# A change to a kernel

A Trainium2 kernel in raw Bass. Each change is traced through the code before it is run; then its result is given, and at the end why.

## The inputs

From the reference program:

~~~python
D_MODEL = 1024
BATCH = 1
SEQ = 256
DEPTH = 2
HEAD_DIM = 64
ROT_DIM = HEAD_DIM // 4
ROPE_THETA = 500000.0
EPS = 1e-6
Q_BLOCK = 128
A_HEADS = 4
IDX_HEADS = 8
IDX_DIM = 64
INDEX_TOPK = 256
B_HEADS = 4
MOBA_BLOCK = 256
MOBA_TOPK = 3
MOBA_Q_CHUNK = 16
C_HEADS = 4
C_VDIM = 2 * HEAD_DIM
D_FF = 2816
WIDTH_A = A_HEADS * HEAD_DIM
WIDTH_B = B_HEADS * HEAD_DIM
WIDTH_C = C_HEADS * C_VDIM
MIX_WIDTH = WIDTH_A + WIDTH_B + WIDTH_C
IN_SPLITS = (A_HEADS * HEAD_DIM, HEAD_DIM, HEAD_DIM, IDX_HEADS * IDX_DIM, IDX_DIM, IDX_HEADS,
             B_HEADS * HEAD_DIM, B_HEADS * HEAD_DIM, B_HEADS * HEAD_DIM,
             C_HEADS * 2 * HEAD_DIM, C_HEADS * 2 * HEAD_DIM, C_HEADS * C_VDIM,
             D_MODEL, D_MODEL, D_MODEL)
IN_WIDTH = sum(IN_SPLITS)
GDN_HEADS = 8
GDN_DK = 128
GDN_DV = 128
GDN_CONV = 4
CHUNK = 64
CNV_CH = 1024
CNV_K = 31
W_Q = GDN_HEADS * GDN_DK
W_K = GDN_HEADS * GDN_DK
W_V = GDN_HEADS * GDN_DV
W_Z = GDN_HEADS * GDN_DV
W_BETA = GDN_HEADS
def setup_inputs(seed=0):
    out = dict(first_inputs(seed))
    for name, value in second_inputs(seed + 1).items():
        if name != "x":
            out[name + "_2"] = value
    return out
def setup_inputs(seed=0):
    import zlib
    import numpy as np
    out = dict(_drawn_inputs(seed))
    spreads = {}
    factors = {'ffn1_norm_pre_2': 3.247,
     'ffn1_norm_post_2': 4.784,
     'mix_norm_post_2': 3.25,
     'gdn_norm_w_2': 11.846,
     'cnv_pw1_b_2': 4.087,
     'cnv_ln_g_2': 9.733,
     'cnv_ln_b_2': 4.214,
     'ffn2_norm_pre_2': 4.865,
     'ffn2_norm_post_2': 20.233,
     'cnv_b_o_2': 7.399}
    for name, (base, spread) in spreads.items():
        noise = np.random.default_rng([zlib.crc32(name.encode()), seed]).standard_normal(out[name].shape)
        drawn = base * np.exp(spread * noise) if base else spread * noise
        out[name] = __import__('jax').numpy.asarray(drawn.astype(out[name].dtype))
    for name, factor in factors.items():
        out[name] = (out[name] * factor).astype(out[name].dtype)
    return out
~~~

## The kernel

This version passes the check below. Parts that the changes do not touch are left out, as marked.

~~~python
import math
from contextlib import ExitStack
import numpy as np
import concourse.bass as bass
from concourse import mybir
F32 = mybir.dt.float32
F32R = mybir.dt.float32r
I32 = mybir.dt.int32
ALU = mybir.AluOpType
ACT = mybir.ActivationFunctionType
AX = mybir.AxisListType
P = 128
D = 1024
KB = D // P
S = 256
# ... lines 16 to 24 left out
HD = 64
# ... lines 26 to 56 left out
PART_WIDTHS = {FFN_TILES + 4 * i + m: 2 * n for i, (_, _, n) in enumerate(MIX1_TILES[:N_PROJ]) for m in range(4) if n < 512}
BANK_OF = {"VC": 0, "SA": 2, "QI": 0, "VB": 2, "BB": 0, "QC": 2, "KC": 0}
TURNED = ("SA", "QI", "BB", "QC", "KC")
NORMED = {"SA": 320, "BB": 512, "QC": 512, "KC": 512}
HEAD_TYPES = {"SA": ((0, 4, 0), (4, 5, 1), (6, 7, None)), "QI": ((0, 8, None),), "BB": ((0, 4, 2), (4, 8, 3)),
              "QC": ((0, 8, 4),), "KC": ((0, 8, 5),)}
HEADS_OUT = {"SA": ((6, 2, 0), (1, 1, 1), (0, 1, None)), "QI": ((2, 4, None),), "BB": ((8, 2, 2), (10, 2, 3)),
             "QC": ((12, 4, 4),), "KC": ((16, 4, 5),)}
MIX2_TILES = ([(f"GLU_{n}{i}", c + 512 * i, 512) for i in range(2) for n, c in (("G", M_GLU + D), ("A", M_GLU))]
              + [(f"QKV{i}", M_QKV + 512 * i, 512) for i in range(6)]
# ... lines 67 to 72 stand in the diff
    def __init__(self, sem, plan, name, env, once=False):
        self.sem, self.names, self.env, self.count, self.once = sem, [], env, 0, once
        self.plan = plan.setdefault(name, [])
    def did(self, event):
        if event not in self.names:
            self.names.append(event)
        assert not self.plan or self.plan[self.count % len(self.plan)] == event, event
        self.count += 1
        return 1
    def at(self, event, lay=None):
# ... lines 83 to 87 left out
class Tiles:
# ... lines 89 to 94 left out
    def turn(self, i=0):
        return self.quads + self.it + ((self.k + i) // SLOTS + 1)
    def landed(self):
        return self.turn() * 32
# ... lines 99 to 109 left out
def program(nc, a, out, plan):
# ... lines 111 to 114 left out
    with ExitStack() as ctx:
        def sb(name, shape, dt=F32):
            return ctx.enter_context(nc.sbuf_tensor(name, [P] + shape, dt))[:]
        def sem(name):
            return ctx.enter_context(nc.semaphore(name))
# ... lines 120 to 143 left out
        ident = sb("ident", [P])
# ... lines 145 to 159 left out
        PS = ctx.enter_context(nc.psum_tensor("PS", [P, 8, 512], F32))
# ... lines 161 to 189 left out
        def bank(b, at=0, to=512):
            return PS[:, b, at:to]
# ... lines 192 to 259 left out
        def load_parts(sp, t, parts):
            hold(sp, "sync", lo[t.slot()], t.turn())
# ... lines 262 to 264 left out
        def load_tile(sp, t, part):
            dst = slot(t.slot())
            if len(part.shape) == 3:
                dst = dst.rearrange("p (k n) -> p k n", n=part.shape[2])[:, 0:part.shape[1], :]
            h = part.shape[1] // 2
            load_parts(sp, t, [(dst[:, 0:h], part[:, 0:h]), (dst[:, h:2 * h], part[:, h:2 * h])])
# ... lines 271 to 309 left out
        def _(sp):
            load_x(sp, 0)
            for lay in range(LAYERS):
                t = Tiles(lay * (T1 // SLOTS))
                for half in range(2):
                    if half == 1:
# ... lines 316 to 318 left out
                        for key, blocks in (("w_branch", (2, 3, 0, 1, 4, 5, 6, 7)), ("w_out", range(KB))):
                            for c in blocks:
                                load_tile(sp, t, a[key][lay][c * P:(c + 1) * P, :])
                    load_ffn(sp, t, kmajor(a["ffn_w_gate"][lay, half]), kmajor(a["ffn_w_up"][lay, half]),
                             a["ffn_w_down"][lay, half])
                assert t.k == T1
            if BLOCKS > 1:
                for lay in range(LAYERS):
                    t = Tiles(lay * (T2 // SLOTS) + LAYERS * (T1 // SLOTS))
                    for half in range(2):
                        if half == 1:
                            w = kmajor(a["mix_w_in_2"][lay])
                            for n_, (name, c, n) in enumerate(MIX2_TILES):
# ... lines 332 to 337 left out
                        w = kmajor(a[f"ffn{half + 1}_w_in_2"][lay])
                        load_ffn(sp, t, w[:, :, 0:DFF], w[:, :, DFF:2 * DFF], a[f"ffn{half + 1}_w_out_2"][lay],
                                 lambda: (load_post(sp, stage2(lay, 2 * half), lay, f"ffn{half + 1}_norm_post_2"),
                                          load_ba(sp, lay) if half == 0 else None))
# ... lines 342 to 389 left out
        m1, alc, atc, Tc, Uc = ([quarter(n, c, i) for c in range(QT)] for n, i in (
            ("gbm", 0), ("al", 0), ("al", 1), ("T", 0), ("T", 1)))
        m1n = [m1[c].rearrange("p h n -> p (h n)")[:, 0:P].rearrange("p (h n) -> p h n", h=4) for c in range(QT)]
        half = [slice(b * HD, (b + 1) * HD) for b in range(2)]
# ... lines 394 to 411 left out
        def high(e, t, n=1):
            for _ in range(n):
# ... lines 414 to 417 left out
                act_(dst, src, ACT.Copy).then_inc(hi_ready, 1)
                t.k += 1
        def low(e, t, n=1, engine=None):
            for _ in range(n):
                e.wait_ge(hi_ready, t.number() + 1)
                dst, src = part_views(t, wl)
                (engine or v_).tensor_tensor(dst, src, part_views(t, wh)[0], ALU.subtract).then_inc(lo[t.slot()], 1)
                t.k += 1
        def low_ready(pe, t, i=0):
            pe.wait_ge(lo[t.slot(i)], t.turn(i) + 1)
        def lower(ap, l):
            w = 1 << l
            return ap.rearrange("p (i y) -> p i y", y=2 * w)[:, :, 0:w]
# ... lines 431 to 451 left out
        mm = nc.tensor.matmul
        act_ = nc.scalar.activation
        v_ = nc.vector
        def pe_down(pe, t, b0, tiles, rhs, ready, sig, middle=None, halves=False):
            tr, name = sig
            def part(i, c, ms, frees):
# ... lines 458 to 486 left out
        def pe_down_tok(pe, t, tiles, lhs, ready, sig, by_half=False, between=lambda: None, inner=lambda: None):
            tr, name = sig
            def part(i, c, q, frees, hs=(0, 1)):
# ... lines 490 to 541 left out
        def pe_ffn(pe, t, ff, s, tag, first_at, by_half=False, between=lambda: None, down_at=None, inner=lambda: None):
            def turn(c):
                for q in range(QT):
                    pe.wait_ge(ff[2].sem, ff[2].at(f"{tag}.h{c}.{q}"))
                if c >= 2:
                    pe.wait_ge(ff[2].sem, ff[2].at(f"{tag}.hl{c - 2}"))
                for j in range(2):
                    for q in range(QT):
                        o = j * S + q * P
                        ins = nc.tensor.transpose(bank(4 + c % 2, o, o + P), act2[:, c % 2, q, j * P:(j + 1) * P], ident[:])
                ins.then_inc(ff[0].sem, ff[0].did(f"{tag}.ht{c}"))
# ... lines 553 to 571 left out
            for c in range(1, CHUNKS):
                if c >= 3:
                    pe.wait_ge(ff[2].sem, ff[2].at(f"{tag}.h{c - 3}.1"))
                for kp in range(4):
# ... lines 576 to 586 left out
                    if kp == 0:
                        turn(c - 1)
# ... lines 589 to 591 left out
            def ready(c):
                if c == 1:
                    turn(CHUNKS - 1)
# ... lines 595 to 599 left out
        def pe_mix1(pe, t, tr, so, s, lay):
# ... lines 601 to 630 left out
            def turn(name):
                c = TURNED.index(name)
                if name != "QI":
                    pe.wait_ge(tr[2].sem, tr[2].at("y." + name))
                if name in ("SA", "QI"):
                    pe.wait_ge(tr[1].sem, tr[1].at("cp.KI" if name == "SA" else "cp.QI"))
                if c:
                    pe.wait_ge(tr[1].sem, tr[1].at("hd." + TURNED[c - 1]))
                for i in range(4):
                    for q in range(QT):
                        o = i % 2 * S + q * P
                        ins = nc.tensor.transpose(bank(4 + i // 2, o, o + P), ybuf[:, c % 2, q, i * P:(i + 1) * P], ident[:])
                ins.then_inc(tr[0].sem, tr[0].did("t." + name))
            def index(j):
# ... lines 645 to 650 left out
                for i_, pair_ in enumerate(zip(even, odd)):
                    for p_, h in enumerate(pair_):
                        r = slice(p_ * HD, (p_ + 1) * HD)
                        ins = mm(bank(6 + p_, i_ * nk, (i_ + 1) * nk),
                                 heads[r, 2 + h // 2, q * P:(q + 1) * P], heads[r, 0, 0:nk], start=True, stop=True)
                ins.then_inc(tr[0].sem, tr[0].did(f"index{j + 1}"))
            def after(name, m):
                if (name, m) == ("QI", 2):
                    turn("SA")
                elif (name, m) == ("VB", 2):
                    turn("QI")
# ... lines 662 to 665 left out
                elif (name, m) == ("QC", 2):
                    turn("BB")
                elif (name, m) == ("KC", 0):
                    index(4)
                elif (name, m) == ("KC", 2):
                    turn("QC")
# ... lines 672 to 710 left out
            for j in range(len(UNITS) + 2):
                if j < len(UNITS):
# ... lines 713 to 718 left out
                    for m in (0, 2, 1, 3):
                        qb, kb, half = maps[gr][m]
                        r = slice(half * HD, (half + 1) * HD)
                        o = (m % 2) * nk
                        ins = mm(bank((6 if j == 0 else 4) + half, o, o + nk), heads[r, qb, q * P:(q + 1) * P],
                                 heads[r, kb, 0:nk], start=True, stop=True)
                    ins.then_inc(so[0].sem, so[0].did(f"s{j}"))
                if j == 0:
                    gate(lambda: turn("KC"))
                else:
                    gate()
                if 1 <= j <= len(UNITS):
# ... lines 731 to 737 left out
                    for m in range(nm):
                        for kb in range(q + 1):
                            i = m * (q + 1) + kb
                            ins = nc.tensor.transpose(bank(6 + i // 4, (i % 4) * P, (i % 4 + 1) * P),
                                                      src[:, m, kb, :], ident[:])
                    ins.then_inc(so[0].sem, so[0].did(f"t{u}"))
                if j == len(UNITS):
                    for i in range(2):
                        pe.wait_ge(so[1].sem, so[1].at(f"sqc{i}"))
                        mm(bank(4 + i), ones[:], sqp(i), start=True,
                           stop=True).then_inc(so[0].sem, so[0].did(f"ssc{i}"))
                if j >= 2:
# ... lines 750 to 759 left out
                    for m, kb in order:
# ... lines 761 to 769 left out
                        ins = mm(PS[r, gi % 2, o:o + P], v, pt[:, m, kb, :], start=(kb == 0), stop=(kb == q),
# ... lines 771 to 800 left out
        dl = second["delta"]
        cv = second["conv"]
        def pe_beta_decay(pe, s):
            pe.wait_ge(m2[2].sem, m2[2].at("ba.l"))
            for k in range(KB):
                pe.wait_ge(xl_made, part_of(s, 1, k))
                w = [z[:, k].rearrange("p i n -> p (i n)") for z in (ba_h, ba_l)]
                _, ins = three(PS[0:40, 4, 0:S], w, xblk(k), k == 0, k == KB - 1)
# ... lines 809 to 821 left out
        def pe_mix2(pe, t, s):
# ... lines 823 to 827 left out
            def tokens():
                for j, ev in ((0, "gsum1"), (1, "beta")):
                    pe.wait_ge(m2[2].sem, m2[2].at(ev))
                    for c in range(QT):
                        src = lg[AROWS, 3, c * P:(c + 1) * P] if j == 0 else ab[0:8, 1, c * P:(c + 1) * P]
                        at = AROWS if j == 0 else slice(0, 8)
                        ins = nc.tensor.transpose(bank(4 + j, 8 * c, 8 * c + 8), src, ident[at, at])
                ins.then_inc(m2[0].sem, m2[0].did("tok"))
            def sums(j):
# ... lines 837 to 842 left out
                mm(bank(4), ones, sqp(2 * (n % 2) + j % 2), start=True, stop=True).then_inc(
# ... lines 844 to 874 left out
        def pe_delta(pe, t):
# ... lines 876 to 880 left out
                name, m = FILL[fills[0] // 4], fills[0] % 4
                fills[0] += 1
                if m == 0:
                    prev = "QKV5" if name == FILL[0] else FILL[FILL.index(name) - 1]
                    pe.wait_ge(m2[1].sem, m2[1].at("cp." + prev))
                pe_tile2(pe, t, name, m, 0)
            def four(b, f):
# ... lines 888 to 893 stand in the diff
                        ins = mm(PS[r, 3 + 2 * c, h * HD:(h + 1) * HD], src[c][r, h, :], ident[r, r], start=True, stop=True)
                did(ins, f"{g}.tr{l}.{c}")
            for g in range(2):
                q_, k_, v_h = (lambda h, c, o_=o_: heads[:, o_ + 4 * g + h, c * P:(c + 1) * P] for o_ in (0, 8, 16))
                for c in range(QT):
                    X, Y = 2 + 2 * c, 3 + 2 * c
                    tk = slice(c * P, (c + 1) * P)
# ... lines 901 to 913 left out
                    for h in range(4):
                        at = slice(h * P, (h + 1) * P)
                        i = 4 * g + h
                        ins = mm(bank(X)[:, at], ident[AROWS, 32 + i:33 + i].to_broadcast([8, P]), lg[AROWS, 3, tk], start=True, stop=True)
                        if h == 3:
                            did(ins, f"{g}.gb.{c}")
                        ins = mm(bank(Y)[:, at], ident[0:8, i:i + 1].to_broadcast([8, P]), ab[0:8, 1, tk], start=True, stop=True)
                    did(ins, f"{g}.bb.{c}")
                fill()
                for c in range(QT):
# ... lines 924 to 928 left out
                    did(four(2 + 2 * c, lambda h, o: mm(o, k_(h, c), k_(h, c), start=True, stop=True)), f"{g}.kk.{c}")
                fill()
                for c in range(QT):
                    wv(f"{g}.at0.{c}")
                    did(four(2 + 2 * c, lambda h, o: mm(o, k_(h, c), q_(h, c), start=True, stop=True)), f"{g}.qk.{c}")
                    wv(f"{g}.at.{c}")
                    did(four(3 + 2 * c, lambda h, o: nc.tensor.transpose(o, k_(h, c), ident)), f"{g}.kt.{c}")
                fill()
                pe.wait_ge(m2[1].sem, m2[1].at(f"silu{4 + g}"))
                for c in range(QT):
                    wv(f"{g}.qkt.{c}")
                    did(four(2 + 2 * c, lambda h, o: nc.tensor.transpose(o, v_h(h, c), ident)), f"{g}.vt.{c}")
                    wv(f"{g}.kx.{c}")
                    wv(f"{g}.U0.{c}")
                    turn(0, c, Uc)
                fill()
                for l in range(1, 6):
                    for c in range(QT):
                        pe.wait_ge(dl[3].sem, dl[3].at(f"{g}.al{l}.{c}"))
                        if l == 1:
                            wa(f"{g}.T0.{c}")
                            wv(f"{g}.vx.{c}")
# ... lines 951 to 970 stand in the diff
                lo_, up = half
                for c in range(QT):
                    wv(f"{g}.T5.{c}")
                    for h in range(4):
                        ins = mm(PS[up, 2 + 2 * c, h * HD:(h + 1) * HD], DU["at", c][lo_, h, up], Tc[c][lo_, h, :],
                                 start=True, stop=True)
                    did(ins, f"{g}.m6.{c}")
                    turn(5, c, Tc)
                fill()
                for c in range(QT):
                    wa(f"{g}.mc6.{c}")
                    wa(f"{g}.U5.{c}")
                    for h in range(4):
                        ins = mm(PS[lo_, 2 + 2 * c, S + h * HD:S + (h + 1) * HD], m1[c][up, h, :], DU["U", c][up, h, up],
                                 start=True, stop=True)
                    did(ins, f"{g}.pu6.{c}")
                for c in range(QT):
                    U = DU["U", c]
                    wv(f"{g}.U6.{c}")
                    did(four(2 + 2 * c, lambda h, o: mm(o, U[:, h, :], DU["vx", c][:, h, :], start=True, stop=True)), f"{g}.u.{c}")
                did(four(5, lambda h, o: mm(o, DU["kx", 1][:, h, :], DU["U", 1][:, h, :], start=True, stop=True)), f"{g}.w")
# ... lines 992 to 996 left out
                did(four(3, lambda h, o: mm(o, DU["kx", 0][:, h, :], DU["u", 0][:, h, :], start=True, stop=True)), f"{g}.s")
                did(four(2, lambda h, o: mm(o, DU["u", 0][:, h, :], DU["qkt", 0][:, h, :], start=True, stop=True)), f"{g}.o.0")
                wa(f"{g}.wc")
                wa(f"{g}.sc")
                did(four(4, lambda h, o: mm(o, wT[:, h, :], st[:, h, :], start=True, stop=True)), f"{g}.ws")
# ... lines 1002 to 1004 left out
                def both(h, o):
                    mm(o, st[:, h, :], qd[:, h, :], start=True, stop=False)
                    return mm(o, DU["u", 1][:, h, :], DU["qkt", 1][:, h, :], start=False, stop=True)
# ... lines 1008 to 1013 left out
            for i in range(4):
                wa(f"osq{i}")
                did(mm(bank(NORM_BANKS[i]), ones, sqp(i), start=True, stop=True), f"os{i}")
            fill()
            fill()
        def pe_setup(pe):
# ... lines 1020 to 1022 left out
            for k in range(KB):
                ins = nc.tensor.transpose(bank(1, k * ROWS1, (k + 1) * ROWS1), rows[0:ROWS1, k * P:(k + 1) * P],
                                          ident[0:ROWS1, 0:ROWS1])
# ... lines 1026 to 1029 left out
            nc.tensor.transpose(bank(3, 0, SMALL), srow[0:SMALL, :], ident[0:SMALL, 0:SMALL]).then_inc(
                pro_pe.sem, pro_pe.did("small"))
            pe_idle(ones, 4, P)
        def pe_setup2(pe, c):
            if c == 10:
                pe.wait_ge(params2_in, N_PARAM2)
                for b in range(2):
                    for k in range(4):
                        ins = nc.tensor.transpose(bank(6 + b, k * ROWS2, (k + 1) * ROWS2),
                                                  rows[0:ROWS2, (4 * b + k) * P:(4 * b + k + 1) * P],
                                                  ident[0:ROWS2, 0:ROWS2])
                    if b == 0:
                        ins = nc.tensor.transpose(bank(6, 4 * ROWS2, 4 * ROWS2 + LAYERS), srow[0:LAYERS, :],
                                                  ident[0:LAYERS, 0:LAYERS])
# ... lines 1044 to 1072 left out
        def act_rstd(e, tr, tag, src, scale, eps, n, i=0, ready=None, name=None):
# ... lines 1074 to 1079 left out
        def act_parts(e, tr, dst, src, made, name):
            for b in range(4):
                e.wait_ge(*made(b))
                act_(blk2(dst, b), blk2(src, b), ACT.Copy).then_inc(tr[1].sem, tr[1].did(f"{name}{b}"))
# ... lines 1084 to 1089 left out
        def act_root(e, tr, lay, made, tag, col, n=1, bias=None):
# ... lines 1091 to 1099 left out
        def act_post(e, tr, lay, tag, q, made, scale=1.0):
# ... lines 1101 to 1103 left out
            act_sum(e, tr, f"{tag}.ss{q}", 2 + q, PS[:, 2 * q:2 * q + 2, :].rearrange("p b n -> p (b n)"),
# ... lines 1105 to 1120 left out
        def act_mix_in(e, t, tr, s, gain, post=None):
# ... lines 1122 to 1137 left out
            else:
# ... lines 1139 to 1145 left out
                for b in (2, 3):
                    act_(tok(sqt, b), tok(x, b), ACT.Copy, scale=rs[:, 1:2]).then_inc(xn_made, 1)
            act_xh(e, s, 1, range(KB), gain)
        def act_ffn(e, t, ff, tr, s, tag, gain, post=None, midway=lambda: None, more=1, chunk=lambda c: None):
            if s == 0:
# ... lines 1151 to 1159 left out
                act_(small[:], bank(3, 0, SMALL), ACT.Copy).then_inc(pro_act.sem, pro_act.did("small"))
# ... lines 1161 to 1190 left out
            def turned(c):
                e.wait_ge(ff[0].sem, ff[0].at(f"{tag}.ht{c}"))
                act_(hh[:, 2 * c * S:(2 * c + 2) * S], bank(4 + c % 2), ACT.Copy).then_inc(
# ... lines 1194 to 1205 left out
        def act_mix1(e, t, tr, so):
            def made(name):
                e.wait_ge(tr[0].sem, tr[0].at("p." + name))
                return PS[:, BANK_OF[name]:BANK_OF[name] + 2, :]
# ... lines 1210 to 1218 left out
            def take(name):
                e.wait_ge(tr[0].sem, tr[0].at("t." + name))
                at = 0
                for to, n, r in HEADS_OUT[name]:
                    src = PS[:, 4:6, :].rearrange("p b n -> p (b n)")[:, at:at + n * S]
                    dst = heads[:, to:to + n, :].rearrange("p b s -> p (b s)")
                    if r is None:
                        ins = act_(dst, src, ACT.Copy)
# ... lines 1227 to 1236 left out
            act_(vc, made("VC"), ACT.Copy).then_inc(tr[1].sem, tr[1].did("cp.VC"))
# ... lines 1238 to 1240 left out
            act_(va, sa[:, :, 320:384], ACT.Copy).then_inc(tr[1].sem, tr[1].did("cp.VA"))
            act_(wi, sa[:, :, 448:456], ACT.Copy, scale=float((8 * 64) ** -0.5)).then_inc(tr[1].sem, tr[1].did("cp.WI"))
            high(e, t, 1)
            e.wait_ge(tr[2].sem, tr[2].at("r.SA"))
            act_(ybuf[:, 0, :, 384:512].rearrange("p t (i d) -> p t i d", i=2),
                 sa[:, :, 384:448].unsqueeze(2).to_broadcast([P, QT, 2, HD]), ACT.Copy).then_inc(
# ... lines 1247 to 1253 left out
            act_(ybuf[:, 1], made("QI"), ACT.Copy).then_inc(tr[1].sem, tr[1].did("cp.QI"))
# ... lines 1255 to 1257 left out
            act_(vb, made("VB")[:, :, 0:256], ACT.Copy).then_inc(tr[1].sem, tr[1].did("cp.VB"))
# ... lines 1259 to 1284 left out
            for j in range(len(UNITS) + 2):
# ... lines 1286 to 1296 left out
                if 1 <= j <= len(UNITS):
# ... lines 1298 to 1301 left out
                    src = PS[:, 6:8, :].rearrange("p b n -> p (b n)")
                    act_(ptb[:, u % 2, 0:n], src[:, 0:n], ACT.Copy).then_inc(so[1].sem, so[1].did(f"pt{u}"))
                if j >= 2:
# ... lines 1305 to 1308 left out
                    act_(oT1[:, b0:b0 + 2, q * P:(q + 1) * P], pair((u // 2) % 2)[:, :, q * P:(q + 1) * P],
                         ACT.Copy).then_inc(so[1].sem, so[1].did(f"o{u}"))
# ... lines 1311 to 1314 left out
                    if gr == "B" and q == 1:
                        e.wait_ge(so[1].sem, so[1].at(f"o{u}"))
                        act_(blk2(oh, 1), blk2(oT1, 1), ACT.Copy).then_inc(so[1].sem, so[1].did("oh1"))
# ... lines 1318 to 1320 left out
            act_(blk2(oh, 0), blk2(oT1, 0), ACT.Copy).then_inc(so[1].sem, so[1].did("oh0"))
# ... lines 1322 to 1327 left out
            for i in range(2):
                e.wait_ge(so[2].sem, so[2].at(f"nc{i}"))
                act_(blk2(oh, 2 + i), blk2(oT1, 2 + i), ACT.Copy).then_inc(so[1].sem, so[1].did(f"oh{2 + i}"))
            high(e, t, 4)
            for b in range(4):
                e.wait_ge(tr[2].sem, tr[2].at(f"mc{b}"))
                act_(blk2(xh, b), bank(4 + b), ACT.Copy).then_inc(tr[1].sem, tr[1].did(f"mh{b}"))
                high(e, t, 1)
            high(e, t, 8 - AHEAD - 2)
        def both_banks(b):
            return PS[:, b:b + 2, :].rearrange("p i n -> p (i n)")
        def act_ba():
            e = nc.scalar
            e.wait_ge(ba_in, 16 * (env.lay + 1))
            act_(ba_h[:, :, 0:4, :], ba_raw[:, :, 0:1, :].to_broadcast([P, KB, 4, 8]), ACT.Copy)
            act_(ba_h[:, :, 4, :], ba_raw[:, :, 1, :], ACT.Copy).then_inc(m2[1].sem, m2[1].did("ba.h"))
        def act_mix2(e, t):
# ... lines 1345 to 1372 left out
            act_(ab[0:8, 1, :], PS[0:8, 4, 0:S], ACT.Tanh, scale=0.5).then_inc(m2[1].sem, m2[1].did("cp.BETA"))
# ... lines 1374 to 1383 left out
            act_(gtok, bank(4, 0, 16).rearrange("p (t h) -> p t h", t=QT), ACT.Copy).then_inc(m2[1].sem, m2[1].did("gtok"))
            act_(ngtok, bank(4, 0, 16).rearrange("p (t h) -> p t h", t=QT), ACT.Copy, scale=-1.0).then_inc(m2[1].sem, m2[1].did("ngtok"))
            act_(bgtok, bank(4, 0, 16).rearrange("p (t h) -> p t h", t=QT), ACT.Exp).then_inc(m2[1].sem, m2[1].did("egtok"))
            act_(btok, bank(5, 0, 16).rearrange("p (t h) -> p t h", t=QT), ACT.Copy).then_inc(m2[1].sem, m2[1].did("btok"))
            high(e, t, 3)
            tables(SILU_TANH)
            for n in range(6):
# ... lines 1391 to 1408 left out
                act_(qpad[:, n % 2, :, CTAPS - 1:], both_banks((n + 1) % 2 * 2).rearrange("p (b s) -> p b s", b=4), ACT.Copy).then_inc(
                    m2[1].sem, m2[1].did(f"cp.QKV{n}"))
            act_delta(e, t, lambda: silu(5))
        def act_delta(e, t, last_silu):
# ... lines 1413 to 1417 left out
            def copy(dst, b, n):
                act_(dst, four(b), ACT.Copy).then_inc(dl[1].sem, dl[1].did(n))
# ... lines 1420 to 1443 left out
            for g in range(2):
# ... lines 1445 to 1452 left out
                    fill()
                for c in range(QT):
                    wp(f"{g}.tr0.{c}")
                    act_(Tc[c], bank(3 + 2 * c, 0, S).rearrange("p (h n) -> p h n", h=4), ACT.Copy).then_inc(
                        dl[1].sem, dl[1].did(f"{g}.T0.{c}"))
                fill()
                def blocks(b, n):
                    return bank(b, 0, 4 * n).rearrange("p (h n) -> p h n", h=4)
# ... lines 1461 to 1467 stand in the diff
                    if l <= 3 - g:
                        fill()
                for c in range(QT):
                    wp(f"{g}.m6.{c}")
                    act_(m1[c][half[1]], blocks(2 + 2 * c, HD)[half[1]], ACT.Copy).then_inc(
                        dl[1].sem, dl[1].did(f"{g}.mc6.{c}"))
                    wp(f"{g}.tr5.{c}")
                    for r in half:
                        ins = act_(DU["U", c][r, :, r], blocks(3 + 2 * c, HD)[r], ACT.Copy)
                    ins.then_inc(dl[1].sem, dl[1].did(f"{g}.U5.{c}"))
# ... lines 1478 to 1484 left out
                if g == 1:
                    e.wait_ge(cv[0].sem, cv[0].at("mean.sum"))
                    act_(bank(6, 0, S), bank(6, 0, S), ACT.Copy, scale=1.0 / D).then_inc(cv[1].sem, cv[1].did("mean"))
# ... lines 1488 to 1509 left out
            def part(b):
                e.wait_ge(dl[2].sem, dl[2].at(f"oz{b}"))
                act_(blk2(oh, b), bank(NORM_BANKS[b]), ACT.Copy).then_inc(dl[1].sem, dl[1].did(f"oh{b}"))
# ... lines 1513 to 1517 left out
            part(0)
# ... lines 1519 to 1523 left out
            part(1)
            tables(SILU_TANH)
            fill(True)
            part(2)
            high(e, t, 1)
            part(3)
            high(e, t, 1)
            for k in range(KB):
# ... lines 1532 to 1540 left out
                if k % 2 == 1:
                    e.wait_ge(cv[1].sem, cv[1].at(f"cvs{k}"))
                    act_(blk2(xh, b), bank(CONV_BANKS[b]), ACT.Copy).then_inc(cv[1].sem, cv[1].did(f"ch{b}"))
# ... lines 1544 to 1552 left out
            for b in range(4):
                e.wait_ge(m2[2].sem, m2[2].at(f"mb{b}"))
                act_(blk2(xh, b), bank(4 + b), ACT.Copy).then_inc(m2[1].sem, m2[1].did(f"mh{b}"))
# ... lines 1556 to 1558 left out
        def _(e):
# ... lines 1560 to 1562 left out
            act_(cols1[:], bank(1, 0, KB * ROWS1).rearrange("p (k r) -> p k r", k=KB), ACT.Copy).then_inc(
# ... lines 1564 to 1576 left out
            def cols2_made():
                for b in range(2):
                    e.wait_ge(pro_pe.sem, pro_pe.at(f"cols2.{b}"))
                    act_(cols2[:, 4 * b:4 * b + 4, :], bank(6 + b, 0, 4 * ROWS2).rearrange("p (k r) -> p k r", k=4),
                         ACT.Copy).then_inc(pro_act.sem, pro_act.did(f"cols2.{b}" if b == 0 else "cols2.1b"))
                act_(small2[:], bank(6, 4 * ROWS2, 4 * ROWS2 + LAYERS), ACT.Copy).then_inc(
# ... lines 1583 to 1598 left out
            for lay in range(LAYERS):
# ... lines 1600 to 1610 left out
                if lay == 0:
                    e.wait_ge(pro_dve.sem, pro_dve.at(f"half{LAYERS - 1}"))
# ... lines 1613 to 1627 left out
        def dve_xl(e, s, q, ks, gain):
            for k in ks:
                at = slice(q * P, (q + 1) * P)
                e.wait_ge(xh_made, part_of(s, q, k // 2 * 2 + 1))
                v_.scalar_tensor_tensor(xl[:, k, at], xt_bank(s, q, k), gain(k), xh[:, k, at], ALU.mult, ALU.subtract).then_inc(
                    xl_made, 1)
        def dve_parts(e, tr, dst, src, highs, made, name, blocks=range(4)):
            for b in blocks:
                e.wait_ge(tr[1].sem, tr[1].at(f"{made}{b}"))
                v_.tensor_tensor(blk2(dst, b), blk2(src, b), blk2(highs, b), ALU.subtract).then_inc(
                    tr[2].sem, tr[2].did(f"{name}{b}"))
        def low_merged(e, tr, b):
            e.wait_ge(tr[1].sem, tr[1].at(f"mh{b}"))
            v_.tensor_tensor(blk2(xl, b), bank(4 + b), blk2(xh, b), ALU.subtract).then_inc(tr[2].sem, tr[2].did(f"ml{b}"))
        def dve_post(e, tr, tag, loaded, lay, by_half=False):
# ... lines 1643 to 1682 left out
        def dve_ffn(e, t, ff, tr, s, tag, gain, update=None, midway=lambda: None, chunk=lambda c: None):
# ... lines 1684 to 1715 left out
            def turned(c):
                e.wait_ge(ff[1].sem, ff[1].at(f"{tag}.hh{c}"))
                at = slice(2 * c * S, (2 * c + 2) * S)
                v_.tensor_tensor(hl[:, at], bank(4 + c % 2), hh[:, at], ALU.subtract).then_inc(
# ... lines 1720 to 1730 left out
        def dve_index(e, tr, j):
# ... lines 1732 to 1734 left out
            for i, h in enumerate(hs):
# ... lines 1736 to 1745 left out
        def dve_topk(e, tr, q, r):
# ... lines 1747 to 1753 left out
            if r == TOPK // 8 - 1:
                nk = P * (q + 1)
                step(e, tr, v_.tensor_tensor(ibias[q], work[q], isc[q], ALU.not_equal), f"kept{q}")
                step(e, tr, v_.tensor_scalar(ibias[q], ibias[q], 1.0, -NEG, ALU.subtract, ALU.mult), f"bias{q}")
                step(e, tr, v_.tensor_tensor(ibias[q], ibias[q], cmask[:, S - nk:S], ALU.add), f"ibias{q}")
        def dve_mix1(e, tr, so, lay):
# ... lines 1760 to 1764 left out
            def normed(name):
# ... lines 1766 to 1773 left out
                ins = v_.tensor_tensor(by_head(ybuf[:, c, :, 0:w_]), by_head(PS[:, b:b + 2, 0:w_]),
# ... lines 1775 to 1829 left out
            for j, (gr, q) in enumerate(UNITS):
# ... lines 1831 to 1850 left out
                if gr[0] == "C":
# ... lines 1852 to 1854 left out
                    ins = v_.tensor_tensor(z[:, 0:2, :], z[:, 0:2, :], z[:, 2:4, :], ALU.subtract)
# ... lines 1856 to 1881 left out
            for b in range(4):
# ... lines 1883 to 1886 left out
                v_.tensor_tensor(bank(4 + b), bank(4 + b), blk2(merged, b), ALU.add).then_inc(tr[2].sem, tr[2].did(f"mc{b}"))
            low_merged(e, tr, 3)
        def dve_setup(e):
# ... lines 1890 to 1892 left out
            for i, f in enumerate(inv_freq):
# ... lines 1894 to 1901 left out
        def dve_angles(e, c):
# ... lines 1903 to 1908 left out
            if c == 3:
# ... lines 1910 to 1914 left out
                step(e, pr, v_.tensor_scalar(red, red, magic, None, ALU.subtract), "turns")
            elif c == 4:
                for i, part in enumerate((c1, c2, c3)):
                    step(e, pr, v_.scalar_tensor_tensor(ang, red, -part, ang, ALU.mult, ALU.add), f"red{i}")
# ... lines 1919 to 1928 left out
        def dve_lambda(e):
# ... lines 1930 to 1932 left out
            for l in range(LAYERS):
                step(e, pr, v_.tensor_tensor(lam[:, l:l + 1], l2[:, l, 0:1], l2[:, l, 1:2], ALU.subtract), f"lam{l}")
# ... lines 1935 to 1950 left out
        def dve_conv(e, n0, n1):
            for n in range(n0, min(n1, 2 * TAPS * 4)):
# ... lines 1953 to 1956 left out
                part = bank(6 + b4 // 2, b4 % 2 * S, (b4 % 2 + 1) * S)
                if tap == 0:
# ... lines 1959 to 1961 left out
                    ins = v_.tensor_scalar(part, src, w, env.g2[:, b, W_B:W_B + 1], ALU.mult, ALU.add)
                else:
                    e.wait_ge(cv[2].sem, cv[2].at(f"cv.{hf}.{tap - 1}.{b4}"))
                    ins = v_.scalar_tensor_tensor(conv[:, b, :] if tap == TAPS - 1 else part, src, w, part, ALU.mult, ALU.add)
                ins.then_inc(cv[2].sem, cv[2].did(f"cv.{hf}.{tap}.{b4}"))
        def dve_ba():
            e = nc.vector
            e.wait_ge(m2[1].sem, m2[1].at("ba.h"))
            v_.tensor_tensor(ba_l[:, :, 0:4, :], ba_raw[:, :, 0:1, :].to_broadcast([P, KB, 4, 8]), ba_h[:, :, 0:4, :], ALU.subtract)
            v_.tensor_tensor(ba_l[:, :, 4, :], ba_raw[:, :, 1, :], ba_h[:, :, 4, :], ALU.subtract).then_inc(
                m2[2].sem, m2[2].did("ba.l"))
        def dve_mix2(e, lay):
# ... lines 1974 to 1986 left out
            def short(n, b0s=(0, 2)):
                e.wait_ge(m2[1].sem, m2[1].at(f"cp.QKV{n}"))
                for b0 in b0s:
                    for tap in range(CTAPS):
                        for b in (b0, b0 + 1):
# ... lines 1992 to 1994 left out
                            part = bank(5, b % 2 * S, (b % 2 + 1) * S)
                            if tap == 0:
                                if n or b0:
                                    e.wait_ge(m2[2].sem, m2[2].at(f"q.{n if b0 else n - 1}.{CTAPS - 1}.{(b + 2) % 4}"))
                                ins = v_.tensor_scalar(part, src, w, None, ALU.mult)
                            else:
                                e.wait_ge(m2[2].sem, m2[2].at(f"q.{n}.{tap - 1}.{b}"))
                                ins = v_.scalar_tensor_tensor(heads[:, 4 * n + b, :] if tap == CTAPS - 1 else part, src, w,
                                                              part, ALU.mult, ALU.add)
# ... lines 2004 to 2011 left out
            step(e, m2, v_.tensor_scalar(ab[AROWS, 0, :], PS[AROWS, 4, 0:S], gd[AROWS, 1, lay:lay + 1], None, ALU.add), "cp.A")
# ... lines 2013 to 2049 left out
            def out_low(i):
                e.wait_ge(dl[1].sem, dl[1].at(f"oh{i}"))
                v_.tensor_tensor(blk2(ol, i), bank(NORM_BANKS[i]), blk2(oh, i), ALU.subtract).then_inc(dl[2].sem, dl[2].did(f"ol{i}"))
# ... lines 2053 to 2070 left out
            for b in range(4):
                e.wait_ge(cv[1].sem, cv[1].at(f"ch{b}"))
                v_.tensor_tensor(blk2(xl, b), bank(CONV_BANKS[b]), blk2(xh, b), ALU.subtract).then_inc(
# ... lines 2074 to 2089 left out
        def dve_delta(e, taps):
# ... lines 2091 to 2094 left out
            tt = v_.tensor_tensor
            for g in range(2):
                hs = slice(4 * g, 4 * g + 4)
                for c in range(QT):
                    wp(f"{g}.gb.{c}")
                    did(tt(DU["gbm", c], four(2 + 2 * c), bc(tmask, 4), ALU.add), f"{g}.gbm.{c}")
                    if c == 0:
                        did(tt(cdec, four(2)[:, :, P - 1], gtok[:, 0, hs], ALU.subtract), f"{g}.cd0")
                taps(6 - g)
                for c in range(QT):
                    wa(f"{g}.dt.{c}")
                    wp(f"{g}.kk.{c}")
                    did(tt(DU["at", c], four(2 + 2 * c), DU["gbm", c], ALU.mult), f"{g}.at0.{c}")
                    e.wait_ge(dl[2].sem, dl[2].at(f"{g}.at0.{c}"))
                    for r in half:
                        did(tt(atc[c][r], DU["at", c][r, :, r], four(3 + 2 * c)[r, :, r], ALU.mult), f"{g}.at.{c}.{r.start}")
                    off = DU["at", c][half[0], :, half[1]]
                    did(tt(off, off, four(3 + 2 * c)[half[0], :, half[1]], ALU.mult), f"{g}.at.{c}")
                taps(6 - g)
                wa(f"{g}.cdec")
                def unit_lower(c):
                    e.wait_ge(dl[3].sem, dl[3].at(f"{g}.al0.{c}"))
                    did(tt(Uc[c], bc(identc, 4), alc[c], ALU.subtract), f"{g}.U0.{c}")
                for c in range(QT):
                    wp(f"{g}.qk.{c}")
                    did(tt(DU["qkt", c], four(2 + 2 * c), DU["gbm", c], ALU.mult), f"{g}.qkt.{c}")
# ... lines 2121 to 2124 left out
                    did(tt(DU["kx", c], four(3 + 2 * c), bcl(col, P), ALU.mult), f"{g}.kx.{c}")
                unit_lower(1)
                taps(6 - g)
                for c in range(QT):
                    wp(f"{g}.vt.{c}")
                    did(tt(DU["vx", c], four(2 + 2 * c), bcl(btok[:, c, hs], P), ALU.mult), f"{g}.vx.{c}")
                wa(f"{g}.eg")
                did(tt(qd, qd, heads[:, hs, P:S], ALU.mult), f"{g}.qd")
                taps(6 - g)
                for l in range(1, 7):
                    if (g, l) == (1, 6):
                        for i in range(4):
                            e.wait_ge(cv[2].sem, cv[2].at(f"cv.0.{TAPS - 1}.{i}"))
                        v_.tensor_tensor(lnsq[2], blk2(conv, 0), blk2(conv, 1), ALU.add).then_inc(cv[2].sem, cv[2].did("mean.0"))
                        e.wait_ge(cv[2].sem, cv[2].at("mean.0"))
                        v_.tensor_tensor(lnsq[2][:, 0:S], lnsq[2][:, 0:S], lnsq[2][:, S:2 * S], ALU.add).then_inc(
# ... lines 2141 to 2150 stand in the diff
                            did(v_.tensor_scalar(DU["U", c][half[0], :, half[1]], part[half[0]], -1.0, None, ALU.mult),
                                f"{g}.U6.{c}")
                    taps((11, 11, 11, 7, 13, 13)[l - 1] if g == 0 else 7)
                if g == 0:
                    taps(11)
                else:
                    e.wait_ge(cv[2].sem, cv[2].at(f"cv.1.{TAPS - 1}.3"))
                    v_.tensor_tensor(lnsq[3], blk2(conv, 2), blk2(conv, 3), ALU.add).then_inc(cv[2].sem, cv[2].did("mean.all"))
                    e.wait_ge(cv[1].sem, cv[1].at("mean"))
                    for k in range(4):
                        z = conv[:, 2 * k:2 * k + 2, :]
                        v_.tensor_tensor(z, z, bc(bank(6, 0, S), 2), ALU.subtract).then_inc(cv[2].sem, cv[2].did(f"cent{k}"))
                wp(f"{g}.ws")
                wa(f"{g}.uc.1")
                did(tt(DU["u", 1], DU["u", 1], four(4), ALU.subtract), f"{g}.vn")
# ... lines 2166 to 2171 left out
        def _(e):
            dve_setup(e)
            e.wait_ge(pro_act.sem, pro_act.at("cols1"))
            def halves():
                e.wait_ge(pro_act.sem, pro_act.at("cols2.1"))
                e.wait_ge(pro_pool.sem, pro_pool.at("masks"))
                for l in range(LAYERS):
                    z = cols2[:, :, R2 * l + B_G]
                    step(e, (pro_pe, pro_act, pro_dve), v_.tensor_scalar(z, z, 0.5, None, ALU.mult), f"half{l}")
# ... lines 2181 to 2216 left out
        def pool_mix2(e, t):
# ... lines 2218 to 2220 left out
            def masked(g, l):
                for c in range(QT):
# ... lines 2223 to 2228 left out
                    nc.gpsimd.tensor_tensor(alc[c], atc[c], bc(levels[:, l, 0:HD], 4), ALU.mult).then_inc(
# ... lines 2230 to 2243 left out
        def _(e):
            p_ = nc.gpsimd
            T = pro_pool
            n = [0]
            def ok(ins, name=None):
                name = name or f"s{n[0]}"
                n[0] += 1
                ins.then_inc(T.sem, T.did(name))
                e.wait_ge(T.sem, T.at(name))
# ... lines 2253 to 2255 left out
            ok(p_.memset(ident[:], 0.0))
            fill(ident[:], [[-1, P]], 0, 1, ALU.not_equal, 1.0, "ident")
# ... lines 2258 to 2278 left out
            ok(p_.tensor_copy(levels[half[1], 0:6, 0:HD], levels[half[1], 0:6, half[1]]))
            for r in half:
                ok(p_.tensor_copy(identc[r], ident[r, r]))
            for c in range(QT):
                ok(p_.memset(DU["U", c][half[1], :, half[0]], 0.0), "masks" if c == 1 else None)
# ... lines 2284 to 2304 left out
~~~

## The check

Each version is built for the chip and then run in the instruction-level simulator with its race detector on. The run must end, and the outputs must be finite and agree with the reference within bounds. A version can fail by a data race, a semaphore race, a deadlock, NaN or inf, wrong values, a read of memory that it has not written, or a refusal by the build. The simulator fills memory that was never written with NaN and refuses most reads of bytes that still belong to an earlier tile.

## Change 1, to the kernel above

~~~diff
--- before.py
+++ after.py
@@ -67,6 +67,7 @@
               + [(f"GATE{i}", M_GATES + 512 * i, 512) for i in range(4)]
               + [(f"Z{i}", M_Z + 512 * i, 512) for i in range(2)])
 FILL = [n for n, _, _ in MIX2_TILES if n[0] in "GZ" and n[:3] != "GLU"]
+M_AT, PT_AT = 320, 256
 UNITS = [(g, q) for g in ("B", "C0", "C1", "A") for q in range(QT)]
 INDEX_HEADS = [(0, (0, 2, 4, 6)), (0, (1, 3, 5, 7)), (1, (0, 2)), (1, (1, 3)), (1, (4, 6)), (1, (5, 7))]
 class Track:
@@ -888,6 +889,11 @@
                 for h in range(4):
                     ins = f(h, bank(b, h * P, (h + 1) * P))
                 return ins
+            def turn_pairs(l, c, src):
+                for p in range(2):
+                    ins = nc.tensor.transpose(bank(3 + 2 * c, p * P, (p + 1) * P),
+                                              src[c][:, 2 * p:2 * p + 2, :].rearrange("p h n -> p (h n)"), ident)
+                did(ins, f"{g}.tr{l}.{c}")
             def turn(l, c, src):
                 for h in range(4):
                     for r in half:
@@ -951,20 +957,28 @@
                         else:
                             wv(f"{g}.T{l - 1}.{c}")
                         for h in range(4):
-                            for r in half:
-                                o = PS[r, 2 + 2 * c, h * 32:(h + 1) * 32].rearrange("p (i y) -> p i y", y=1 << l)
-                                ins = mm(o, alc[c][r, h, :], lower(Tc[c][r, h, :], l), start=True, stop=True)
+                            for b, r in enumerate(half):
+                                if l == 1:
+                                    o = PS[r, 2 + 2 * c, h * 32:(h + 1) * 32]
+                                else:
+                                    o = PS[half[h % 2], 2 + 2 * c + b, M_AT + h // 2 * 32:M_AT + (h // 2 + 1) * 32]
+                                ins = mm(o.rearrange("p (i y) -> p i y", y=1 << l), alc[c][r, h, :],
+                                         lower(Tc[c][r, h, :], l), start=True, stop=True)
                         did(ins, f"{g}.m{l}.{c}")
                         if l > 1:
-                            turn(l - 1, c, Tc)
+                            turn_pairs(l - 1, c, Tc)
                     for c in range(QT):
                         wa(f"{g}.mc{l}.{c}")
                         if l > 1:
                             wa(f"{g}.U{l - 1}.{c}")
                         for h in range(4):
-                            for r in half:
-                                ins = mm(PS[r, 2 + 2 * c, S + h * 32:S + (h + 1) * 32], Uc[c][r, h, :], m1n[c][r, h, :],
-                                         start=True, stop=True)
+                            for b, r in enumerate(half):
+                                if l == 1:
+                                    at, i = r, h
+                                else:
+                                    at, i = half[h % 2], 2 * (h // 2) + b
+                                o = PS[r, 2 + 2 * c + h % 2, PT_AT + h // 2 * 32:PT_AT + (h // 2 + 1) * 32]
+                                ins = mm(o, Uc[c][at, i, :], m1n[c][at, i, :], start=True, stop=True)
                         did(ins, f"{g}.pt{l}.{c}")
                     if l <= 3 - g:
                         fill()
@@ -1461,7 +1475,12 @@
                 for l in range(1, 6):
                     for c in range(QT):
                         wp(f"{g}.m{l}.{c}")
-                        act_(m1n[c], blocks(2 + 2 * c, 32), ACT.Copy).then_inc(dl[1].sem, dl[1].did(f"{g}.mc{l}.{c}"))
+                        if l == 1:
+                            ins = act_(m1n[c], blocks(2 + 2 * c, 32), ACT.Copy)
+                        else:
+                            ins = act_(m1n[c].rearrange("p (i b) n -> p b i n", b=2),
+                                       PS[:, 2 + 2 * c:4 + 2 * c, M_AT:M_AT + 64].rearrange("p b (i n) -> p b i n", i=2), ACT.Copy)
+                        ins.then_inc(dl[1].sem, dl[1].did(f"{g}.mc{l}.{c}"))
                         if l > 1:
                             wp(f"{g}.tr{l - 1}.{c}")
                             act_(Uc[c], blocks(3 + 2 * c, HD), ACT.Copy).then_inc(dl[1].sem, dl[1].did(f"{g}.U{l - 1}.{c}"))
@@ -2141,10 +2160,13 @@
                             cv[2].sem, cv[2].did("mean.1"))
                     for c in range(QT):
                         if l < 6:
-                            T = lower(Tc[c].rearrange("p h n -> p (h n)"), l)
                             wp(f"{g}.pt{l}.{c}")
-                            part = bank(2 + 2 * c, S, S + P).rearrange("p (i y) -> p i y", y=1 << l)
-                            did(tt(T, T, part, ALU.subtract), f"{g}.T{l}.{c}")
+                            w = 1 << l
+                            T = Tc[c].rearrange("p (i b) (k y) -> p b i k y", b=2, y=2 * w)[:, :, :, :, 0:w]
+                            part = PS[:, 2 + 2 * c:4 + 2 * c, PT_AT:PT_AT + 64].rearrange("p b (i k y) -> p b i k y", i=2, y=w)
+                            for i in range(2):
+                                ins = tt(T[:, :, i], T[:, :, i], part[:, :, i], ALU.subtract)
+                            did(ins, f"{g}.T{l}.{c}")
                         else:
                             wp(f"{g}.pu6.{c}")
                             part = bank(2 + 2 * c, S, 2 * S).rearrange("p (h n) -> p h n", h=4)
~~~

### Trace

1. The hunks, in order.
 - Constants `M_AT, PT_AT = 320, 256`: column offsets inside a PSUM bank.
 - New `turn_pairs`: two 128x128 transposes into bank 3+2c, columns 0:256, signalling `tr{l}.{c}`.
 - PE level loop: for l >= 2 the m products go to banks 2+2c and 3+2c, columns 320:384. `turn_pairs` replaces `turn`. The pt products go to banks 2+2c and 3+2c, columns 256:320.
 - ACT: for l >= 2 the `mc` copy reads both banks, columns 320:384, into `m1n[c]`.
 - DVE: the T update reads both banks, columns 256:320, as two instructions and one signal.

2. Layout of `turn_pairs`. `src[c][:, 2p:2p+2, :]` is [128, 128], with free index (h%2)*64+n. The output partition is therefore (h%2)*64+n, and the column is p*128 plus the source partition. For h=3 and lower-half source b=1, the block lands on partitions 64:128, columns 192:256. ACT copies `blocks(3 + 2 * c, HD)` into `Uc[c]`, so this is block i=3 on half 1. The pt line uses `half[h % 2], 2 * (h // 2) + b`, giving half 1 and i=3. The indices agree.

3. Layout of m at l=2, h=1, b=1. The stationary `alc[c][64:128, 1, :]` and moving `lower(Tc[c][64:128, 1, :], 2)` share partitions 64:128. The moving view is 8 groups of 4, or 32 columns. The output is partitions 64:128, bank 3+2c, columns 320:352, viewed as 8 by 4. For h=2, b=0 it is partitions 0:64, bank 2+2c, columns 352:384. The ACT copy maps bank b and piece i to `m1n` index 2i+b. For h=1, b=1 that is index 1, and pt reads `m1n[c][half[1], 1]`. The pieces agree, and every byte of the copied [128, 2, 64] window is written by the eight products.

4. Layout of pt and T. The pt output for head h goes to bank 2+2c+h%2, column 256 + (h//2)*32, on the partitions of half b. DVE splits `Tc` as h=2i+b and reads bank b, piece i. For h=3 both sides name bank 3+2c, columns 288:320. At l=1, k=16 and w=2; at l=5, k=1 and w=32; both fill 32 columns. At l=1, pt uses `at, i = r, h`, matching the old `m1n` copy and the initial `Uc`, where `turn(0, c, Uc)` and `U0` still use the old layout. The two T instructions touch disjoint pieces; the signal is on the second. Does the first need its own signal? The Trainium skill says VectorE is strict FIFO and that a held start follows earlier work; the pieces are independent and the update reads one PSUM tensor each, so the values are right.

5. Could two row tiles of TensorE collide in one bank? For l >= 2, row tile b writes only bank 2+2c+b in m, and row tile h%2 writes only bank 2+2c+h%2 in pt. At l=1, row tile b writes only partitions `r`, so two row tiles in one bank use different quadrants. Within one level's m and pt products this question closes on the output expressions; from one level to the next, PE's wait on `T{l - 1}.{c}` orders them.

6. Do the new columns overlap live data? Transposes use 0:256, pt 256:320, m 320:384, all within 512. Every product has `start=True, stop=True`, so clearing written bits disturbs no open accumulation. No overlap of bytes appears.

7. Bank ownership between PE and DVE. `m{l}.{c}` waits `wv(f"{g}.T{l - 1}.{c}")` for l > 1, so DVE has read both banks of that c before the next m writes them. At l=1, `wa(f"{g}.T0.{c}")` puts ACT's read of bank 3+2c before the products. The pt products wait for `mc{l}.{c}` and `U{l - 1}.{c}`, so both ACT reads finish before pt writes. DVE then waits `pt{l}.{c}`. These edges hold.

8. Bank ownership between PE and ACT around the transposes. PE, at g=0, l=2, c=0, runs `did(ins, f"{g}.m{l}.{c}")` and then `turn_pairs(l - 1, c, Tc)`. The body of `turn_pairs` has no wait. It writes bank 3, columns 0:256, all 128 partitions. ACT runs `wp(f"{g}.m{l}.{c}")` and then copies `PS[:, 2:4, 320:384]`, which includes bank 3 on all 128 partitions. Its `wp(f"{g}.tr{l - 1}.{c}")` comes only after that copy. Is there an edge either way? PE's wait for `mc2.0` stands in the next loop, before pt, hence after the transposes. ACT's wait for `tr1.0` is after its read. The m2.0 increment releases ACT while PE goes on to write bank 3. No edge orders the pair.

9. Does disjointness of columns excuse it? The old `mc` copy read only bank 2+2c while `turn` wrote bank 3+2c, so the two engines were in different banks. The new copy adds bank 3+2c. The Trainium skill's PSUM page says a TensorE write and a ScalarE access in the same bank and quadrant collide even at disjoint columns, with wrong reads and an error, and that guarding must be by bank and quadrant. Here the quadrants are all four.

10. Extent. The same pair exists for c=1 on bank 5: m2.1 is signalled, then `turn_pairs(1, 1, Tc)` writes bank 5 while ACT may copy banks 4 and 5. It recurs at l=3, 4 and 5, and for g=1. At l=1 there is no transpose and the copy reads only bank 2+2c. At l=6 `m6` stays in bank 2+2c, and `turn(5, c, Tc)` writes 3+2c while `mc6` reads 2+2c, which is clean.

11. Other modes. The semaphore events keep their names and counts: one each of `m`, `tr`, `mc`, `pt`, `T` per level and c, in the same order, so waits still resolve and no cycle appears. The new operands are fp32 on PSUM for ACT and DVE, with at most one PSUM tensor input, and the views have at most three free dimensions. The cross-half placement, rows 64:128 to partitions 0:64, has the form that the `pu6` product also uses.

12. Weighing. The arithmetic and index maps hold and nothing points to a build refusal. The one fault met is the unordered ScalarE read of bank 3+2c against the TensorE transpose into that bank, first at g=0, l=2, c=0. The actual overlap depends on timing, but the missing order is present on every schedule, and a race detector that counts bank conflicts should report it. The remaining doubt is whether the detector works by bank where the bytes are disjoint. The forecast is a data race through a PSUM bank conflict.

Verdict before the run: it fails with a data race (chance of passing: 15 in 100).

### Result

The version failed with a data race.

~~~text
PsumBankConflict: PSUM bank conflict (core 0): Activation READ(PS) and the earlier PE WRITE(PS) both use PSUM bank 3, partitions 0-31, and nothing orders them: the earlier instruction is PE instruction #8350 and engine Activation is only synchronized with PE instructions through #8348.
Prior Instruction I-12309 :  PE Matmult out=[dt.float32@PS_set+1664:[[4096, 128], [1, 128]]] in=[dt.float32@ident_set:[[128, 128], [1, 128]], dt.float32@W_set+9140:[[14820, 128], [1, 128]]] start_tensor_calc=True stop_tensor_calc=True is_transpose=True tile_size=(128, 128) tile_position=(0, 0)  update:S[second_delta_products]++1
Current Instruction I-22729 : ACT Activation wait:S[second_delta_products]>=19 out=[dt.float32@W_set+5940:[[14820, 128], [32, 2], [64, 2], [1, 32]]] in=[dt.float32@PS_set+1344:[[4096, 128], [512, 2], [1, 64]], 0, 1, 0] func=ActivationFunctionType.Copy  update:S[second_delta_scalar]++1
~~~

## Trying a fix

Step 8 found it. PE #8350 writes offset 1664, bank 3 column 128, the second `turn_pairs` transpose. The Activation copy starts at 1344, bank 2 column 320, with count 2 and step 512. Its wait for 19 covers PE only through #8348. It needs `tr{l - 1}.{c}` first.

~~~diff
--- before.py
+++ after.py
@@ -1479,9 +1479,9 @@
                             ins = act_(m1n[c], blocks(2 + 2 * c, 32), ACT.Copy)
                         else:
+                            wp(f"{g}.tr{l - 1}.{c}")
                             ins = act_(m1n[c].rearrange("p (i b) n -> p b i n", b=2),
                                        PS[:, 2 + 2 * c:4 + 2 * c, M_AT:M_AT + 64].rearrange("p b (i n) -> p b i n", i=2), ACT.Copy)
                         ins.then_inc(dl[1].sem, dl[1].did(f"{g}.mc{l}.{c}"))
                         if l > 1:
-                            wp(f"{g}.tr{l - 1}.{c}")
                             act_(Uc[c], blocks(3 + 2 * c, HD), ACT.Copy).then_inc(dl[1].sem, dl[1].did(f"{g}.U{l - 1}.{c}"))
                     if l <= 3 - g:
~~~

The two-bank copy now starts after both transposes, for each c, level 2 to 5 and g. The later `Uc` copy keeps that order by position. PE reaches `tr` without needing this level's `mc`, so no cycle arises, and signal counts and order stay. The pt products already wait for both copies. The remaining risk is a second bank conflict or a wrong index hidden by the first fault; the printed waits and views show none. Chance of passing: 88 in 100.

The patched version passed the check.

The check found no race and no wrong value in the patched version, which was run in the simulator and not on a chip. The patch cures the fault by ordering the bank 3+2c transposes before the two-bank read. It gives up the overlap of the m copy with those transposes, and keeps the whole of the change. One moved line covers both values of c, both groups and levels 2 to 5, and no other printed place needs it.

## Why change 1 failed

The deciding rule is in the PSUM page of the Trainium skill: a TensorE write and a ScalarE read may not meet in one bank and quadrant, whatever their columns. Before the change, the bank number alone kept these two apart, so the `tr` wait was needed only for the `Uc` copy.

A run on a chip would be harmed whenever the two overlap: the page reports wrong reads and error 1004 for such pairs.

The trace in hindsight. Step 8 decided it, and step 9 supplied the bank rule.

Step 7 is too wide in "The pt products wait for `mc{l}.{c}` and `U{l - 1}.{c}`": at `l == 1` the pt loop adds only the wait for `mc1`, because the `U` wait stands under `if l > 1`. ACT makes no `U` copy at that level, so no edge is lost.

The result settles step 12's doubt: the checker goes by bank although the bytes are disjoint.

To carry over. When a copy out of PSUM is widened to a second bank, look for every access by another engine to that bank, in a quadrant that the copy reads, even at disjoint columns. Each must be ordered before the copy or after it. A wait that the copying engine makes only after the copy does not put the copy behind such an access.
